# A change to a kernel

A Trainium2 kernel in raw Bass. Each change is traced through the code before it is run; then its result is given, and at the end why.

## The inputs

From the reference program:

~~~python
D_MODEL = 2048
BATCH = 1
SEQ = 512
DEPTH = 1
P_DIM = 256
CONV_CH = 1024
CONV_WIDTH = 31
ATTN_HEADS = 8
ATTN_HEAD_DIM = 64
ATTN_V_DIM = 2 * ATTN_HEAD_DIM
Q_BLOCK = 128
N_BRANCHES = 2
PEER_HEADS = 8
PEER_N_KEYS = 128
PEER_N_EXPERTS = PEER_N_KEYS * PEER_N_KEYS
PEER_KEY_DIM = 256
PEER_HALF = PEER_KEY_DIM // 2
PEER_TOPK = 16
TOKEN_BLOCK = 128
LN_EPS = 1e-5
ALPHA = (2.0 * DEPTH) ** 0.25
BETA = (8.0 * DEPTH) ** -0.25
COL_CONV = 2 * CONV_CH
COL_Q = ATTN_HEADS * 2 * ATTN_HEAD_DIM
COL_K = ATTN_HEADS * 2 * ATTN_HEAD_DIM
COL_V = ATTN_HEADS * ATTN_V_DIM
COL_GATE = N_BRANCHES * D_MODEL
IN_COLS = COL_CONV + COL_Q + COL_K + COL_V + COL_GATE
SPLITS = (COL_CONV, COL_CONV + COL_Q, COL_CONV + COL_Q + COL_K, COL_CONV + COL_Q + COL_K + COL_V)
kernel_name = "hybrid_conv_diffattn_peer_deepnorm"
~~~

The reference program's inputs, by name, type and shape:

~~~text
x: float32 [1, 512, 2048]
p: float32 [1, 1, 512, 256]
w_in: float32 [1, 2048, 9216]
b_gate: float32 [1, 4096]
conv_dw_w: float32 [1, 31, 1, 1024]
conv_dw_b: float32 [1, 1024]
conv_ln_g: float32 [1, 1024]
conv_ln_b: float32 [1, 1024]
conv_w_out: float32 [1, 1024, 2048]
attn_lambda_q1: float32 [1, 64]
attn_lambda_k1: float32 [1, 64]
attn_lambda_q2: float32 [1, 64]
attn_lambda_k2: float32 [1, 64]
attn_subln_g: float32 [1, 128]
attn_w_o: float32 [1, 1024, 2048]
w_out: float32 [1, 2048, 2048]
ln1_g: float32 [1, 2048]
ln1_b: float32 [1, 2048]
peer_w_q: float32 [1, 2048, 2048]
peer_sub_keys: float32 [1, 8, 2, 128, 128]
peer_u: float32 [1, 16384, 2048]
peer_v: float32 [1, 16384, 2048]
ln2_g: float32 [1, 2048]
ln2_b: float32 [1, 2048]
ple_w_proj: float32 [1, 256, 2048]
ple_w_gate: float32 [1, 2048, 2048]
ple_b_gate: float32 [1, 2048]
~~~

## The kernel

This version passes the check below. Parts that the changes do not touch are left out, as marked.

~~~python
from contextlib import ExitStack
import concourse.bass as bass
from concourse import mybir
P = 128
F32 = mybir.dt.float32
F32R = mybir.dt.float32r
U32 = mybir.dt.uint32
ALU = mybir.AluOpType
ACT = mybir.ActivationFunctionType
AX = mybir.AxisListType
D = 2048
T = 512
TT = T // P
KD = D // P
# ... lines 15 to 20 left out
ALPHA = 2.0 ** 0.25
# ... lines 22 to 28 left out
U5 = 128
# ... lines 30 to 39 left out
B7 = B6 + 2 * U6
B8 = B7 + 2 * U7
# ... lines 42 to 45 left out
TD = T - P
NP = PH * TOPK
RT = 64
# ... lines 49 to 52 left out
RING = 4
# ... lines 54 to 60 left out
V_LN1G, V_LN1B, V_LN2G, V_LN2B, V_PLEB, V_BG, V_SUB = 0, 16, 32, 48, 64, 80, 112
NPV = 113
def build(nc, ws, xT, pT, cpar, pvec, lamT, keysT, u_tab, v_tab, out):
    out2 = out.rearrange("b t d -> (b t) d")
    gate_sp = nc.dram_tensor("gate_spill", (2 * KD, P, T), F32).ap()
    x1_sp = nc.dram_tensor("x1_spill", (P, KD, T), F32).ap()
    gelu_sp = nc.dram_tensor("gelu_spill", (NK, P, TD), F32).ap()
    route_sp = nc.dram_tensor("route_spill", (NRT, P, NK * RT), F32).ap()
    with ExitStack() as ctx:
        def sem(name):
            return ctx.enter_context(nc.semaphore(name))
        KB = 1024
# ... lines 73 to 75 left out
        def at(name, offset, shape, dt=F32):
            n = 4
            for s in shape[1:]:
                n *= s
            assert offset + n <= size, (name, offset + n, size)
            return nc.alloc_sbuf_tensor_at(name, shape, dt, offset=base + offset)
        o_raw, o_whi, o_wlo, o_ahi, o_alo, o_r, o_s, o_c = [
            k * KB for k in (0, 16, 32, 48, 80, 112, 144, 176)]
        raw = at("raw", o_raw, [P, 2, 2, 1024])
        whi = at("whi", o_whi, [P, 4, 1024], F32R)
        wlo = at("wlo", o_wlo, [P, 4, 1024], F32R)
        ahi = at("ahi", o_ahi, [P, KD, T], F32R)
        alo = at("alo", o_alo, [P, KD, T], F32R)
        xin = at("xin", o_r, [P, KD, T])
        oThi = at("oThi", o_r, [P, NH, T], F32R)
        oTlo = at("oTlo", o_r + 16 * KB, [P, NH, T], F32R)
        res = at("res", o_r, [P, KD, T])
        gst = at("gst", o_r, [P, NK * RT])
        x1n = at("x1n", o_alo, [P, KD, T])
        urows = at("urows", o_s, [P, RING, D])
        vrows = at("vrows", o_alo, [P, RING, D])
        swhi = at("swhi", o_s, [P, NH, T], F32R)
        conv = at("conv", o_s + 16 * KB, [P, NH, T])
        swlo = at("swlo", o_s + 16 * KB, [P, NH, T], F32R)
        xwhi = [at(f"xwhi{i}", o, [P, 8, TD], F32R) for i, o in enumerate((o_s, o_ahi))]
        xwlo = [at(f"xwlo{i}", o + 12 * KB, [P, 8, TD], F32R) for i, o in enumerate((o_s, o_ahi))]
        yacc = at("yacc", o_s + 24 * KB, [P, D])
        phi = at("phi", o_ahi + 24 * KB, [P, 2, T], F32R)
        plo = at("plo", o_ahi + 28 * KB, [P, 2, T], F32R)
        eT = at("eT", o_s, [P, KD, T])
        c = [o_c]
        def small(name, shape, dt=F32):
            n = 4
            for s in shape[1:]:
                n *= s
            t = at(name, c[0], shape, dt)
            c[0] += (n + 31) // 32 * 32
            return t
        ident = small("ident", [P, P])
# ... lines 115 to 117 left out
        pv = small("pv", [P, NPV])
# ... lines 119 to 123 left out
        eps = small("eps", [P, 1])
# ... lines 125 to 139 left out
        o_after_ln = o_phase + 12 * KB
# ... lines 141 to 155 left out
        std = small("std", [P, T])
# ... lines 157 to 194 left out
        assert c[0] <= o_c
# ... lines 196 to 200 left out
        idxs = small("idxs", [P, RING, 8], U32)
        o_route = c[0]
        i1T = small("i1T", [P, TD])
        i2T = small("i2T", [P, TD])
        gT = small("gT", [P, TD])
        hot1 = small("hot1", [P, 2, 4, P])
        hot2w = small("hot2w", [P, 2, 4, P])
        o_route_end = max(c[0], o_route + 2 * 2 * 2 * TD * 4 + TD * 4)
        c[0] = o_route_end
        c[0] = max(c[0], o_after_ln + 8 * KB)
        hst = small("hst", [P, 2, TD])
        msum2 = at("msum2", c[0] - 3 * KB, [P, T])
        o_p = c[0]
        assert c[0] <= size
        c[0] = o_route
        hg = small("hg", [P, 2, 2, 2 * TD])
        wt = small("wt", [P, TD])
        assert c[0] <= o_route_end
        c[0] = o_p
        hot2 = at("hot2", c[0], [P, 2, 4, P])
        pin = small("pin", [P, 2, T])
        assert c[0] <= size
        c[0] = o_after_ln
        sig = small("sig", [P, 2, T])
        yT = small("yT", [P, 2, T])
        yn = small("yn", [P, 2, TT, P])
        assert c[0] <= size
# ... lines 228 to 234 stand in the diff
        par_in = sem("par_in")
        x_in = [sem(f"x_in{i}") for i in range(KD // 2)]
        const_ok = sem("const_ok")
        x_hi = sem("x_hi")
# ... lines 239 to 261 left out
        ln = [{n: sem(f"{n}{i}") for n in ("mean", "cent", "sqr", "sqr_used", "std_ok", "scaled", "affine", "hi_ok", "lo_ok", "sum")} for i in range(3)]
# ... lines 263 to 276 left out
        evac5 = sem("evac5")
        hot_ok = sem("hot_ok")
        hot_scaled = sem("hot_scaled")
        g_full = sem("g_full")
# ... lines 281 to 287 stand in the diff
        idx_ok = sem("idx_ok")
        rows_in = [sem(f"rows_in{i}") for i in range(RING)]
        dots_ok = sem("dots_ok")
        hd_gelu = sem("hd_gelu")
        yacc_ok = sem("yacc_ok")
        yacc_full = sem("yacc_full")
        yacc_used = sem("yacc_used")
        w_ok = sem("w_ok")
        evac6 = sem("evac6")
        p_in = sem("p_in")
        p_ok = sem("p_ok")
        evac7 = sem("evac7")
        evac8 = sem("evac8")
        y_ok = sem("y_ok")
        yT_full = sem("yT_full")
        yn_ok = sem("yn_ok")
        out_done = [sem("out_done0"), sem("out_done1")]
        block = ctx.enter_context(nc.Block())
        @block.sync
# ... lines 307 to 321 stand in the diff
            def load_gates(j, s):
                j = sp.snap(j)
                sp.dma_start(gl[:, s, 0], gate_sp[j]).then_inc(gl_in[s], 16)
                sp.dma_start(gl[:, s, 1], gate_sp[j + KD]).then_inc(gl_in[s], 16)
            sp.wait_ge(ln[0]["lo_ok"], NH)
# ... lines 327 to 330 left out
            with sp.Fori(0, U2 // 2 - 1) as i:
                for s in range(2):
                    load_unit(2 * i + (B2 // 2 + s), s)
                    nxt = sp.snap(2 * i + s + 2)
                    sp.wait_ge(mix_ok, 2 * i + s + 1)
                    load_gates(nxt, s)
# ... lines 337 to 345 left out
            with sp.Fori(0, U3 // 2 - 1) as i:
                for s in range(2):
                    load_unit(2 * i + (B3 // 2 + s), s)
                    nxt = sp.snap(2 * i + s + 2)
# ... lines 350 to 353 left out
            def spill_x1(q):
                sp.wait_ge(ln[1]["lo_ok"], 4 * q + 4)
                sp.dma_start(x1_sp[:, 4 * q:4 * q + 4], res[:, 4 * q:4 * q + 4]).then_inc(x1_out, 16)
# ... lines 357 to 360 left out
            with sp.Fori(1, U4 // 2) as i:
                for s in range(2):
                    load_unit(2 * i + (B4 // 2 + s), s)
            def expert_loads(first, n):
                with sp.Fori(0, n) as i:
# ... lines 366 to 377 left out
            def load_hg(k, s):
                k2 = sp.snap(k * 2)
                sp.dma_start(hg[:, s, 0].rearrange("p (c t) -> p c t", c=2),
                             gelu_sp[bass.ds(k2, 2)].rearrange("c p t -> p c t")).then_inc(hg_in[s], 16)
                kk = sp.snap(k * 2 * RT)
# ... lines 383 to 388 stand in the diff
            for k in range(2 * (64 - POST)):
                load_unit(B5 // 2 + 2 * POST + k, k % 2)
                if k == 1:
                    sp.wait_ge(tile_out, 64 * NRT)
# ... lines 393 to 404 stand in the diff
            def group_loads(g, first=False, hg_pairs=4):
                for k in range(8):
                    if first and k in (0, 2):
                        for s in range(2):
                            sp.wait_ge(gelu_out[s], 16 * (6 if k == 0 else U5 // 2))
                    if first and k == 0:
                        for pair in range(2):
# ... lines 412 to 417 stand in the diff
            group_loads(0, first=True)
            with sp.Fori(1, 14) as g:
                group_loads(g)
# ... lines 421 to 423 left out
            with sp.Fori(0, (U7 + U8) // 2 - 1) as i:
                for s in range(2):
                    load_unit(2 * i + (B7 // 2 + s), s)
            for s in range(2):
                sp.wait_ge(out_done[s], 16 * KD // 2)
        @block.gpsimd
        def _(pool):
            nc.gpsimd.memset(ones[:], 1.0)
            nc.gpsimd.memset(eps[:], EPS)
            nc.gpsimd.memset(ident[:], 0.0)
# ... lines 434 to 439 left out
            nc.gpsimd.affine_select(out=ident[:], in_=ident[:], compare_op=ALU.not_equal, fill=1.0,
# ... lines 441 to 444 left out
            def lo_part(b, s):
                pool.wait_ge(hi_done, b + 1)
                nc.gpsimd.tensor_tensor(wlo[:, s], raw[:, s // 2, s % 2], whi[:, s].bitcast(F32),
                                        ALU.subtract).then_inc(lo_done, 1)
# ... lines 449 to 462 left out
            pool.wait_ge(lo_done, B7)
            lo_parts(B7, NB - B7)
        @block.tensor
        def _(pe):
            def three(ps_out, hi, lo, xh, xl, first, last):
                pe.matmul(ps_out, hi, xh, start=first, stop=False)
                pe.matmul(ps_out, hi, xl, start=False, stop=False)
                return pe.matmul(ps_out, lo, xh, start=False, stop=last)
            def one_block(b, s, bank, half, wait_x=None, n=T):
                pe.wait_ge(lo_done, b + 1)
                for k in range(8):
                    kk = 8 * half + k
                    if wait_x is not None:
                        pe.wait_ge(wait_x, kk + 1)
                    t = slice(k * P, (k + 1) * P)
                    mm = three(ps[bank][:, 0:n], whi[:, s, t], wlo[:, s, t], ahi[:, kk, 0:n],
                               alo[:, kk, 0:n], kk == 0, kk == KD - 1)
                mm.then_inc(blk_done, 1)
            def norm_mean(i, total):
                pe.wait_ge(ln[i]["sum"], 1)
                pe.matmul(ps_x[:], ones[:], total[:], start=True, stop=True).then_inc(ln[i]["mean"], 1)
            def first_units(b, wait_x):
                for half in range(2):
                    pe.wait_ge(lo_done, b + half + 3)
                    for k in range(8):
# ... lines 488 to 495 stand in the diff
            def norm_var(i, n):
                for k in range(n):
                    pe.wait_ge(ln[i]["sqr"], k + 1)
                    mm = pe.matmul(ps_o[:], ones[:], sq[:, k % 2], start=(k == 0), stop=(k == n - 1))
                    mm.then_inc(ln[i]["sqr_used"], 1)
# ... lines 501 to 503 left out
            def scores(h, b):
# ... lines 505 to 508 left out
                for m in range(2):
                    r = slice(64 * m, 64 * m + 64)
                    mm = pe.matmul(ps_s[m][:, 0:(b + 1) * P], qT[r, b * P:(b + 1) * P],
                                   kT[r, 0:(b + 1) * P], start=True, stop=True)
                mm.then_inc(s_full, 1)
            def turn_v(h):
                pe.wait_ge(evac1, 8 * h + 5)
                for k in range(TT):
                    mm = pe.transpose(ps_o[:, k * P:(k + 1) * P], vT[:, k * P:(k + 1) * P], ident[:])
                mm.then_inc(vtr_full, 1)
            def turn_a(h, b):
# ... lines 520 to 522 left out
                for k in range(b + 1):
                    mm = pe.transpose(ps_t[b % 2][:, k * P:(k + 1) * P], aN[:, k * P:(k + 1) * P], ident[:])
                mm.then_inc(t_full, 1)
            def weigh_v(h, b):
# ... lines 527 to 529 left out
                for k in range(b + 1):
                    mm = pe.matmul(ps_o[:, b * P:(b + 1) * P], aT[:, b % 2, k * P:(k + 1) * P],
                                   vn[:, k], start=(k == 0), stop=(k == b))
                if b == TT - 1:
                    mm.then_inc(o_full, 1)
            def turn_o(h):
                pe.wait_ge(on_ok, h + 1)
                for k in range(TT):
                    mm = pe.transpose(ps_x[:, k * P:(k + 1) * P], on[:, k * P:(k + 1) * P], ident[:])
                mm.then_inc(oT_full, 1)
# ... lines 540 to 584 left out
            def branch_unit(j, s, wait_x=False):
                for half, (xh, xl) in enumerate(((swhi, swlo), (oThi, oTlo))):
                    pe.wait_ge(lo_done, 2 * j + (B2 + half + 1))
                    for k in range(8):
                        if wait_x and half == 0:
                            pe.wait_ge(ln[0]["lo_ok"], k + 1)
                        t = slice(k * P, (k + 1) * P)
                        w = 2 * s + half
                        mm = three(ps[w][:], whi[:, w, t], wlo[:, w, t], xh[:, k], xl[:, k], k == 0, k == 7)
                    mm.then_inc(blk_done, 1)
# ... lines 595 to 616 left out
            def key_scores(hc, s):
                pe.wait_ge(evac4, hc + 1)
                for a in range(TT):
                    mm = pe.matmul(ps_s[s][:, a * P:(a + 1) * P], qs[:, s, a * P:(a + 1) * P],
                                   keys[:, hc], start=True, stop=True)
                mm.then_inc(sc_full, 1)
# ... lines 623 to 632 left out
            pe.wait_ge(res_ok, KD)
# ... lines 634 to 639 left out
            def turn_picks():
                pe.wait_ge(picks_ok, 1)
                for dst, src in ((ps_s[0], gn), (ps_s[1], i1n), (ps_x, i2n)):
                    for a in range(TD // P):
                        mm = pe.transpose(dst[:, a * P:(a + 1) * P],
                                          src[:, a].rearrange("p h k -> p (h k)"), ident[:])
                mm.then_inc(picks_full, 1)
            def route(g, s):
                pe.wait_ge(hot_scaled, g + 1)
                pe.wait_ge(g_evac, g + 1)
                for k in range(4):
                    mm = pe.matmul(ps_g[s][:, k * P:(k + 1) * P], hot1[:, s, k], hot2w[:, s, k],
                                   start=True, stop=True)
                mm.then_inc(g_full, 1)
            def expert_step(i, g=None):
                for s in range(2):
                    pe.wait_ge(evac5, i * 2 + (s + 1))
                    for half in range(2):
                        one_block(i * 4 + (B5 + 2 * s + half), 2 * s + half, s, half, n=TD)
                        if g is not None:
                            route(g + (2 * s + half), half)
# ... lines 661 to 663 left out
            for q in range(4):
                for k in range(4):
                    mm = pe.transpose(ps[(2, 3, 6, 7)[q]][:, k * P:(k + 1) * P],
                                      res[:, 4 * q + k, TD:T], ident[:])
            mm.then_inc(x1t_full, 1)
            with pe.Fori(0, PRE) as i:
# ... lines 670 to 673 left out
            with pe.Fori(0, NRT) as t:
                t = pe.snap(t)
                with pe.Fori(0, 4) as i:
                    expert_step(8 * t + i + PRE, GT * t + 4 * i)
                with pe.Fori(4, 8) as i:
# ... lines 679 to 732 stand in the diff
                for a in range(TT):
                    mm = pe.transpose(ps_t[s][:, a * P:(a + 1) * P], yT[:, s, a * P:(a + 1) * P], ident[:])
                mm.then_inc(yT_full, 1)
            def ple_pair(i, second=False):
                for s in range(2):
                    pe.wait_ge(evac8, 2 * i + (s - 1))
# ... lines 739 to 749 stand in the diff
            turn_y(U8 - 1, 1)
        @block.scalar
        def _(act):
# ... lines 753 to 763 stand in the diff
                        act.wait_ge(ln[i]["sqr_used"], k - 1)
                    act.activation(sq[:, k % 2], src[:, k], ACT.Square).then_inc(ln[i]["sqr"], 1)
                act.wait_ge(ln[i]["sqr_used"], n)
                act.activation(std[:], ps_o[:], ACT.Sqrt, bias=eps[:], scale=1.0 / (n * P)
                               ).then_inc(ln[i]["std_ok"], 1)
            def norm_affine(i, n, dst, hi, func, gain, bias, between=None):
                for k in range(n):
                    if between is not None:
                        between(k)
                    act.wait_ge(ln[i]["scaled"], k + 1)
                    act.activation(dst[:, k], nrm[:, k % 2], func, bias=bias(k), scale=gain(k)
                                   ).then_inc(ln[i]["affine"], 1)
                    act.drain()
                    act.activation(hi[:, k], dst[:, k], ACT.Copy).then_inc(ln[i]["hi_ok"], 1)
            act.sem_inc(evac1, 2)
            act.sem_inc(evac5, 2)
# ... lines 780 to 783 left out
            for s in range(4):
                if s == 2:
                    for q in range(KD // 2):
# ... lines 787 to 793 stand in the diff
                act.wait_ge(max_ok, 4 * h + b + 1)
                n = (b + 1) * P
                for m in range(2):
                    e = act.activation(sc[:, m, 0:n], sc[:, m, 0:n], ACT.Exp, bias=nmx[:, m:m + 1],
                                       accum_out=sums[:, m:m + 1])
                act.drain().then_inc(exp_ok, 1)
            def take_aT(h, b):
                act.wait_ge(t_full, 4 * h + b + 1)
                n = (b + 1) * P
                act.copy(aT[:, b % 2, 0:n], ps_t[b % 2][:, 0:n]).then_inc(aT_ok, 1)
            def take_gate(g, bank, slot):
                act.activation(gout[:, slot], ps[bank][:], ACT.Sigmoid, bias=pv[:, bass.ds(g + V_BG, 1)]
# ... lines 806 to 813 left out
            def head(h, first=False):
                for n in range(16):
                    step(16 * h + n, n % 4)
                    if n == 4 and not first:
                        take_o(h - 1)
                    if n == 1:
                        act.mul(qT[:], ps[0][:], 0.125).then_inc(evac1, 1)
                    if n == 3:
                        act.copy(kT[:], ps[1][:]).then_inc(evac1, 1)
                    if n == 5:
                        act.copy(vT[:], ps[0][:]).then_inc(evac1, 1)
                        softmax_exp(h, 0)
                    if n == 6:
                        act.wait_ge(vtr_full, h + 1)
                        act.copy(vn[:].rearrange("p a b -> p (a b)"), ps_o[:]).then_inc(vn_ok, 1)
                    if n == 7:
                        act.copy(glu[:, W - 1:], ps[1][:]).then_inc(evac1, 1)
# ... lines 831 to 833 left out
                    if n == 9:
                        act.activation(sg[:], ps[0][:], ACT.Sigmoid).then_inc(evac1, 1)
# ... lines 836 to 886 left out
            with act.Fori(0, PH) as i:
                for s in range(4):
                    step(4 * i + (B4 + s), s)
                    if s % 2 == 1:
                        act.copy(qs[:, s // 2], ps[s // 2][:]).then_inc(evac4, 1)
# ... lines 892 to 901 left out
            def expert_step(i, first=False, scale=None, take=None):
                for s in range(4):
                    step(i * 4 + (B5 + s), s)
                    if s % 2 == 1:
# ... lines 906 to 908 left out
                        act.activation(hst[:, u], ps[u][:, 0:TD], ACT.Gelu_apprx_tanh).then_inc(evac5, 1)
# ... lines 910 to 915 left out
            def routing_tile(t, first=False):
# ... lines 917 to 927 left out
                with act.Fori(1, 3) as i:
# ... lines 929 to 934 left out
                with act.Fori(5, 8) as i:
                    expert_step(8 * t + i + PRE)
            act.wait_ge(x1t_full, 1)
            for q in range(4):
                act.copy(x1n[:, 4 * q:4 * q + 4, TD:T],
                         ps[(2, 3, 6, 7)[q]][:].rearrange("p (k d) -> p k d", k=4)).then_inc(x1n_ok, 1)
            expert_step(0, first=True)
            with act.Fori(1, PRE - 1) as i:
# ... lines 943 to 947 left out
            with act.Fori(1, NRT) as t:
                routing_tile(act.snap(t))
            with act.Fori(POST, 64) as i:
                expert_step(i)
            act.wait_ge(dots_ok, 1)
            act.activation(hd[:], hd[:], ACT.Gelu_apprx_tanh).then_inc(hd_gelu, 1)
# ... lines 954 to 970 stand in the diff
                    act.wait_ge(out_done[s], (m - s) * 8)
                act.copy(yn[:, s].rearrange("p a b -> p (a b)"), ps_t[s][:]).then_inc(yn_ok, 1)
                act.drain()
                act.dma_start(out2.rearrange("(a p) (j d) -> j p a d", p=P, d=P)[m], yn[:, s]
                              ).then_inc(out_done[s], 16)
            def ple_pair(i, first=False, last=False):
                for s in range(4):
                    b = 4 * i + (B8 + s)
                    if last:
                        act.wait_ge(blk_done, b + 1)
                    else:
                        step(b, s)
                    if s % 2 == 0 and not (first and s == 0):
                        m, ms = 2 * i + (s // 2 - 1), 1 - s // 2
                        take_y(m, ms, first and s == 2)
                    if s % 2 == 1:
# ... lines 987 to 993 stand in the diff
            take_y(U8 - 1, 1)
        @block.vector
        def _(dve):
# ... lines 997 to 999 left out
            dve.tensor_tensor(lamp[:], lamv[:, 0:4:2], lamv[:, 1:4:2], ALU.mult).then_inc(lam_prod, 1)
            dve.tensor_scalar(sub8[:], pv[:, V_SUB:V_SUB + 1], 1.0 - LAM0, None, ALU.mult)
            dve.wait_ge(lam_exp, 1)
            dve.tensor_tensor(nlam[:], lame[:, 1:2], lame[:, 0:1], ALU.subtract)
            dve.drain()
            dve.tensor_scalar(nlam[:], nlam[:], -LAM0, None, ALU.add)
            dve.wait_ge(const_ok, 1)
            dve.drain().then_inc(setup_ok, 1)
            for q in range(KD // 2):
                k = slice(2 * q, 2 * q + 2)
                dve.wait_ge(x_hi, q + 1)
                dve.tensor_tensor(alo[:, k], xin[:, k], ahi[:, k].bitcast(F32), ALU.subtract
                                  ).then_inc(x_pair, 2)
            def attention_weights(h, b):
# ... lines 1014 to 1016 left out
                for m in range(2):
                    st = dve.scalar_tensor_tensor(sc[:, m, 0:n], nd[:, T - n:], cur[:, C_SLOPE:C_SLOPE + 1],
                                                  ps_s[m][:, 0:n], ALU.mult, ALU.add)
                st.then_inc(s_free, 1)
                dve.drain()
                dve.tensor_reduce(nmx[:], sc[:, :, 0:n], AX.X, ALU.max, negate=True).then_inc(max_ok, 1)
# ... lines 1023 to 1031 left out
                dve.scalar_tensor_tensor(aN[:, 0:n], sc[:, 0, 0:n], rcp[:, 0:1], sc[:, 1, 0:n],
                                         ALU.mult, ALU.add).then_inc(a_ok, 1)
# ... lines 1034 to 1071 left out
            def norm(i, n, src, after):
                dve.drain().then_inc(ln[i]["sum"], 1)
                dve.wait_ge(ln[i]["mean"], 1)
                for k in range(n):
                    dve.scalar_tensor_tensor(src[:, k], ps_x[:], -1.0 / (n * P), src[:, k],
                                             ALU.mult, ALU.add).then_inc(ln[i]["cent"], 1)
                dve.wait_ge(ln[i]["std_ok"], 1)
                dve.reciprocal(rstd[:], std[:])
                dve.drain()
                for k in range(n + 1):
                    if k < n:
                        if k >= 2:
                            dve.wait_ge(ln[i]["affine"], k - 1)
                        dve.tensor_tensor(nrm[:, k % 2], src[:, k], rstd[:], ALU.mult
                                          ).then_inc(ln[i]["scaled"], 1)
                    if k >= 1:
                        dve.wait_ge(ln[i]["hi_ok"], k)
                        after(k - 1)
            def after_conv(k):
                dve.tensor_tensor(swlo[:, k], conv[:, k], swhi[:, k].bitcast(F32), ALU.subtract
                                  ).then_inc(ln[0]["lo_ok"], 1)
            norm(0, NH, conv, after_conv)
            with dve.Fori(0, U2 // 2) as i:
                for s in range(2):
                    dve.wait_ge(gl_in[s], 32 * i + 32)
                    dve.wait_ge(blk_done, 4 * i + (B2 + 2 * s + 2))
                    dve.tensor_tensor(gl[:, s, 0], gl[:, s, 0], ps[2 * s][:], ALU.mult)
                    dve.tensor_tensor(gl[:, s, 1], gl[:, s, 1], ps[2 * s + 1][:], ALU.mult).then_inc(evac2, 1)
# ... lines 1100 to 1104 left out
                    dve.tensor_tensor(alo[:, 2 * i + s], mt[:], ahi[:, 2 * i + s].bitcast(F32),
                                      ALU.subtract).then_inc(mix_ok, 1)
            def residual_pair(i, first=False):
                for s in range(2):
                    dve.wait_ge(xr_in[s], 16 * i + 16)
                    dve.wait_ge(blk_done, 4 * i + (B3 + 2 * s + 2))
                    dve.scalar_tensor_tensor(res[:, 2 * i + s], xr[:, s], ALPHA, ps[s][:],
                                             ALU.mult, ALU.add).then_inc(res_ok, 1)
# ... lines 1113 to 1120 left out
            def after_ln1(k):
                dve.tensor_tensor(alo[:, k], res[:, k], ahi[:, k].bitcast(F32), ALU.subtract
                                  ).then_inc(ln[1]["lo_ok"], 1)
# ... lines 1124 to 1187 left out
            last = TT - 1
# ... lines 1189 to 1207 left out
            def lo_part(b, s):
                dve.wait_ge(hi_done, b + 1)
                dve.tensor_tensor(wlo[:, s], raw[:, s // 2, s % 2], whi[:, s].bitcast(F32),
                                  ALU.subtract).then_inc(lo_done, 1)
# ... lines 1212 to 1238 left out
            dve.wait_ge(lo_done, DVE_LO)
# ... lines 1240 to 1252 left out
            def expert_weights(g, k, q):
# ... lines 1254 to 1256 left out
                dve.tensor_tensor(wt[:].rearrange("p (a t) -> p a t", a=NRT),
                                  hg[:, s, 0, (k % 2) * TD:(k % 2 + 1) * TD].rearrange("p (a t) -> p a t", a=NRT),
                                  hg[:, s, 1].rearrange("p (a c t) -> p c a t", a=NRT, c=2)[:, k % 2], ALU.mult)
# ... lines 1260 to 1262 left out
                dve.tensor_tensor(xwlo[q][:, k], wt[:], xwhi[q][:, k].bitcast(F32), ALU.subtract
                                  ).then_inc(w_ok, 1)
            def add_rows(n, m, s, first=False, more=True):
                dve.drain()
                dve.wait_ge(rows_in[s], 16 * m + (16 + 16 * NP // RING))
                w = hd[:, bass.ds(n, 1)]
                if first:
                    dve.tensor_scalar(yacc[:], vrows[:, s], w, None, ALU.mult)
                else:
                    dve.scalar_tensor_tensor(yacc[:], vrows[:, s], w, yacc[:], ALU.mult, ALU.add)
                dve.drain()
                if more:
                    name_rows(n + RING, s)
            for k in range(8):
                expert_weights(0, k, 0)
                if k >= 5:
                    lo_part(B6 + k - 5, k - 5)
            lo_part(B6 + 3, 3)
# ... lines 1281 to 1294 stand in the diff
                        if u == 0:
                            expert_weights(g + 1, 0, 1 - q)
                        if u < 7:
# ... lines 1298 to 1307 stand in the diff
                            ad = dve.tensor_tensor(r, r, p, ALU.add)
                    ad.then_inc(evac6, 1)
                    if last:
                        for n in range(2):
                            dve.drain()
                            if u == 0 and n == 0:
                                dve.tensor_copy(msum2[:, 0:TD], res[:, 0, 0:TD])
# ... lines 1315 to 1342 stand in the diff
            norm(2, KD, res, after_ln2)
            with dve.Fori(0, U8 // 2) as i:
                for s in range(2):
                    dve.wait_ge(evac8, 2 * i + s + 1)
                    dve.tensor_tensor(sig[:, s], sig[:, s], eT[:, 2 * i + s], ALU.mult)
                    dve.drain()
                    dve.tensor_tensor(yT[:, s], sig[:, s], res[:, 2 * i + s], ALU.add).then_inc(y_ok, 1)
def kernel(**inputs):
# ... lines 1351 to 1354 left out
    def units(w):
        return w.reshape(2, 8, P, -1, P).transpose(3, 2, 0, 1, 4).reshape(-1, P, 2, 1024)
    win = units(a["w_in"][0])
    conv_v, conv_g = win[0:8], win[8:16]
    q, k, v, gates = win[16:24], win[24:32], win[32:40], win[40:72]
    heads = [np.concatenate([q[h:h + 1], k[h:h + 1], v[h:h + 1], conv_v[h:h + 1], conv_g[h:h + 1],
                             gates[3 * h:3 * h + 3]]) for h in range(NH)]
    branch = np.stack([a[n][0].reshape(8, P, KD, P).transpose(2, 1, 0, 3).reshape(KD, P, 1024)
                       for n in ("conv_w_out", "attn_w_o")], axis=2)
# ... lines 1364 to 1371 stand in the diff
        return x.reshape(-1, P).T
    cols = [a["conv_dw_w"][0, :, 0].reshape(W, NH, P).transpose(2, 1, 0)]
    cols += [chunks(a[n][0])[:, :, None] for n in ("conv_dw_b", "conv_ln_g", "conv_ln_b")]
    cols.append(np.broadcast_to(slopes.astype(np.float32)[None, :, None], (P, NH, 1)))
    cols.append(np.zeros((P, NH, NCPAR - C_SLOPE - 1), np.float32))
    arrays = {
        "ws": ws,
        "xT": a["x"][0].T.reshape(KD, P, T).transpose(1, 0, 2),
        "pT": a["p"][0, 0].T.reshape(2, P, T).transpose(1, 0, 2),
# ... lines 1381 to 1388 left out
    order = ("ws", "xT", "pT", "cpar", "pvec", "lamT", "keysT", "u_tab", "v_tab")
# ... lines 1390 to 1396 left out
~~~

## The check

Each version is built for the chip and then run in the instruction-level simulator with its race detector on. The run must end, and the outputs must be finite and agree with the reference within bounds. A version can fail by a data race, a semaphore race, a deadlock, NaN or inf, wrong values, a read of memory that it has not written, or a refusal by the build. The simulator fills memory that was never written with NaN and refuses most reads of bytes that still belong to an earlier tile.

## Change 1, to the kernel above

~~~diff
--- before.py
+++ after.py
@@ -228,7 +228,7 @@
         ps = [ctx.enter_context(nc.psum_tensor(f"bank{i}", [P, T], F32)) for i in range(8)]
         ps_t, ps_s, ps_x, ps_o = ps[2:4], ps[4:6], ps[6], ps[7]
         ps_g = (ps[2], ps[4])
-        raw_in = [sem("raw_in0"), sem("raw_in1")]
+        raw_in = [sem(f"raw_in{i}") for i in range(4)]
         hi_done = sem("hi_done")
         lo_done = sem("lo_done")
         blk_done = sem("blk_done")
@@ -281,7 +281,7 @@
         g_evac = sem("g_evac")
         gelu_out = [sem("gelu_out0"), sem("gelu_out1")]
         tile_out = sem("tile_out")
-        x1_in = sem("x1_in")
+        x1_in = [sem(f"x1_in{i}") for i in range(4)]
         hg_in = [sem(f"hg_in{i}") for i in range(2)]
         x1t_full = sem("x1t_full")
         x1n_ok = sem("x1n_ok")
@@ -307,15 +307,18 @@
         def _(sp):
             def load_unit(u, s):
                 nxt = sp.snap(u + 2)
-                sp.wait_ge(lo_done, 2 * u + 2)
-                sp.dma_start(raw[:, s], ws[nxt]).then_inc(raw_in[s], 16)
+                for half in range(2):
+                    sp.wait_ge(lo_done, 2 * u + (half + 1))
+                    sp.dma_start(raw[:, s, half], ws[nxt, :, half]).then_inc(raw_in[2 * s + half], 16)
             sp.dma_start(par[:], cpar).then_inc(par_in, 16)
             sp.dma_start(pv[:], pvec).then_inc(par_in, 16)
             sp.dma_start(lamv[:], lamT).then_inc(par_in, 16)
-            sp.dma_start(raw[:, 0], ws[0]).then_inc(raw_in[0], 16)
+            for half in range(2):
+                sp.dma_start(raw[:, 0, half], ws[0, :, half]).then_inc(raw_in[half], 16)
             for q in range(KD // 2):
                 sp.dma_start(xin[:, 2 * q:2 * q + 2], xT[:, 2 * q:2 * q + 2]).then_inc(x_in[q], 16)
-            sp.dma_start(raw[:, 1], ws[1]).then_inc(raw_in[1], 16)
+            for half in range(2):
+                sp.dma_start(raw[:, 1, half], ws[1, :, half]).then_inc(raw_in[2 + half], 16)
             with sp.Fori(0, (U1 + U1T) // 2) as i:
                 for s in range(2):
                     load_unit(2 * i + s, s)
@@ -383,6 +386,8 @@
                 sp.dma_start(hg[:, s, 1].rearrange("p (a x) -> p a x", a=NRT),
                              route_sp[:, :, bass.ds(kk, 2 * RT)].rearrange("a p x -> p a x")
                              ).then_inc(hg_in[s], 16)
+            def load_res(q):
+                sp.dma_start(res[:, 4 * q:4 * q + 4], x1_sp[:, 4 * q:4 * q + 4]).then_inc(x1_in[q], 16)
             expert_loads(0, PRE)
             with sp.Fori(0, NRT) as t:
                 tile_loads(t)
@@ -393,12 +398,10 @@
                     sp.wait_ge(g_full, TD // 4)
                     for s in range(2):
                         sp.wait_ge(gelu_out[s], 16 * 4)
-                    sp.dma_start(pin[:], pT).then_inc(p_in, 16)
                 if k in (2, 4):
                     load_hg(k // 2 - 1, k // 2 - 1)
-                if k in (3, 5, 7, 11):
-                    q = (3, 5, 7, 11).index(k)
-                    sp.dma_start(res[:, 4 * q:4 * q + 4], x1_sp[:, 4 * q:4 * q + 4]).then_inc(x1_in, 16)
+                if k in (3, 7):
+                    load_res(k // 4)
                 if k in (9, 10):
                     sp.wait_ge(w_ok, 2 * (k - 7) - 2)
                     load_hg(k - 7, k - 9)
@@ -412,6 +415,10 @@
                             sp.wait_ge(w_ok, 6 + 2 * pair)
                             load_hg(4 + pair, pair)
                     load_unit(g * 8 + (B6 // 2 + k), k % 2)
+                    if first and k in (0, 2):
+                        load_res(2 + k // 2)
+                    if first and k == 6:
+                        sp.dma_start(pin[:], pT).then_inc(p_in, 16)
                     if k % 2 == 1 and k // 2 < hg_pairs:
                         sp.wait_ge(w_ok, g * 8 + (8 + k + 1))
                         load_hg(sp.snap(g * 4 + (6 + k // 2)), k // 2 % 2)
@@ -488,8 +495,8 @@
                         pe.wait_ge(wait_x, 8 * half + k + 1)
                         t, kk = slice(k * P, (k + 1) * P), 8 * half + k
                         for u in range(2):
-                            mm = three(ps[u][:], whi[:, 2 * u + half, t], wlo[:, 2 * u + half, t],
-                                       ahi[:, kk], alo[:, kk], kk == 0, kk == KD - 1)
+                            w = (b + 2 * u + half) % 4
+                            mm = three(ps[u][:], whi[:, w, t], wlo[:, w, t], ahi[:, kk], alo[:, kk], kk == 0, kk == KD - 1)
                             if k == 7 and u == 0:
                                 mm.then_inc(blk_done, 1)
                 mm.then_inc(blk_done, 2)
@@ -679,54 +686,55 @@
                     expert_step(8 * t + i + PRE)
             with pe.Fori(POST, 64) as i:
                 expert_step(i)
-            def value_group(g, q):
+            def turn_rows():
+                pe.wait_ge(yacc_ok, 1)
+                for q in range(4):
+                    for k in range(4):
+                        d = slice((4 * q + k) * P, (4 * q + k + 1) * P)
+                        mm = pe.transpose(ps[4 + q][:, k * P:(k + 1) * P], yacc[:, d], ident[:])
+                mm.then_inc(yacc_full, 1)
+            def value_group(g, q, last=False):
                 for u in range(8):
                     pe.wait_ge(evac6, g * 8 + (u + 1))
                     for half in range(2):
                         b, s = g * 16 + (B6 + 2 * u + half), 2 * (u % 2) + half
+                        bank = 2 * ((u + 1) % 2) + half
+                        if u == 1 and half == 0:
+                            pe.wait_ge(evac5, 2 + U5)
                         pe.wait_ge(lo_done, b + 1)
                         for k in range(8):
                             if u == 0 and half == 0:
                                 pe.wait_ge(w_ok, g * 8 + (k + 1))
                             t = slice(k * P, (k + 1) * P)
-                            mm = three(ps[s][:, 0:TD], whi[:, s, t], wlo[:, s, t],
+                            mm = three(ps[bank][:, 0:TD], whi[:, s, t], wlo[:, s, t],
                                        xwhi[q][:, k], xwlo[q][:, k], k == 0, k == 7)
                         mm.then_inc(blk_done, 1)
-            pe.wait_ge(evac5, 2 + U5)
+                    if last and u == 5:
+                        turn_rows()
             pe.wait_ge(g_evac, 2 + TD // 4)
-            with pe.Fori(0, 8) as i:
+            with pe.Fori(0, 7) as i:
                 for q in range(2):
                     value_group(2 * i + q, q)
-            def project(n, first_bank, after=None):
-                pe.wait_ge(lo_done, B7 + n + 1)
+            value_group(14, 0)
+            value_group(15, 1, last=True)
+            def project(n, b, banks, after=None):
+                pe.wait_ge(lo_done, b + 1)
                 for j in range(4):
-                    if n == 1:
-                        pe.wait_ge(yacc_used, j + 1)
+                    if n % 2 == 1 and j == 2:
+                        pe.wait_ge(evac7, 4 * n - 2)
                     for k in range(2):
                         t = slice((2 * j + k) * P, (2 * j + k + 1) * P)
-                        mm = three(ps[first_bank + j][:], whi[:, n, t], wlo[:, n, t],
+                        mm = three(ps[banks[j]][:], whi[:, b % 4, t], wlo[:, b % 4, t],
                                    phi[:, k], plo[:, k], k == 0, k == 1)
                     if j == 1 and after is not None:
                         after()
                 mm.then_inc(blk_done, 1)
-            def mean_of_x2():
-                pe.wait_ge(evac7, 8)
-                norm_mean(2, msum2)
             pe.wait_ge(evac6, 2 + U6)
+            pe.wait_ge(yacc_used, 1)
             pe.wait_ge(p_ok, 1)
-            project(0, 0)
-            pe.wait_ge(yacc_ok, 1)
-            for q in range(4):
-                for k in range(4):
-                    d = slice((4 * q + k) * P, (4 * q + k + 1) * P)
-                    mm = pe.transpose(ps[4 + q][:, k * P:(k + 1) * P], yacc[:, d], ident[:])
-            mm.then_inc(yacc_full, 1)
-            project(1, 4)
-            pe.wait_ge(evac7, 4)
-            project(2, 0, after=mean_of_x2)
+            project(0, B7, (0, 1, 2, 3), after=lambda: norm_mean(2, msum2))
             norm_var(2, KD)
-            pe.wait_ge(evac7, 12)
-            project(3, 2)
+            project(1, B7 + 1, (4, 5, 0, 1))
             def turn_y(m, s):
                 pe.wait_ge(y_ok, m + 1)
                 pe.wait_ge(yn_ok, m + 1)
@@ -739,11 +747,14 @@
                     for half in range(2):
                         one_block(4 * i + (B8 + 2 * s + half), 2 * s + half, s, half)
                         if second and s == 0:
+                            pe.wait_ge(evac7, KD)
                             turn_y(half, half)
                         elif half == 0:
                             turn_y(2 * i + (s - 1), 1 - s)
-            first_units(B8, ln[2]["lo_ok"])
-            pe.wait_ge(evac7, KD)
+            pe.wait_ge(evac7, 8)
+            first_units(B7 + 2, ln[2]["lo_ok"])
+            project(2, B7 + 6, (4, 5, 6, 7))
+            project(3, B7 + 7, (2, 3, 4, 5))
             ple_pair(1, second=True)
             with pe.Fori(2, U8 // 2) as i:
                 ple_pair(i)
@@ -753,11 +764,12 @@
             def hi_part(b, s, unit=None):
                 nxt = b + AHEAD
                 act.wait_ge(blk_done, b + 1)
-                act.wait_ge(raw_in[s // 2], unit)
+                act.wait_ge(raw_in[s], unit)
                 act.activation(whi[:, s], raw[:, s // 2, s % 2], ACT.Copy).then_inc(hi_done, 1)
             def step(b, s):
                 hi_part(b, s, (b - s) * 4 + 32)
             def norm_squares(i, n, src):
+                act.activation(std[:, 0:1], eps[:], ACT.Sqrt)
                 for k in range(n):
                     act.wait_ge(ln[i]["cent"], k + 1)
                     if k >= 2:
@@ -787,7 +799,7 @@
                         act.wait_ge(x_in[q], 16)
                         act.activation(ahi[:, 2 * q:2 * q + 2], xin[:, 2 * q:2 * q + 2], ACT.Copy
                                        ).then_inc(x_hi, 1)
-                act.wait_ge(raw_in[s // 2], 16)
+                act.wait_ge(raw_in[s], 16)
                 act.activation(whi[:, s], raw[:, s // 2, s % 2], ACT.Copy).then_inc(hi_done, 1)
             act.wait_ge(setup_ok, 1)
             def softmax_exp(h, b):
@@ -954,17 +966,20 @@
             with act.Fori(0, U6 // 2) as i:
                 for s in range(4):
                     step(4 * i + (B6 + s), s)
-            def take_e(n, first_bank):
+            def take_e(n, banks):
                 for j in range(4):
-                    act.copy(eT[:, 4 * n + j], ps[first_bank + j][:]).then_inc(evac7, 1)
-            for n in range(3):
-                step(B7 + n, n)
-                take_e(n, 4 * (n % 2))
+                    act.copy(eT[:, 4 * n + j], ps[banks[j]][:]).then_inc(evac7, 1)
+            step(B7, 0)
+            take_e(0, (0, 1, 2, 3))
             norm_squares(2, KD, res)
+            step(B7 + 1, 1)
+            take_e(1, (4, 5, 0, 1))
+            def next_weights(k):
+                if k == 12:
+                    step(B7 + 2, 2)
             norm_affine(2, KD, res, ahi, ACT.Identity,
                         lambda k: pv[:, V_LN2G + k:V_LN2G + k + 1], lambda k: pv[:, V_LN2B + k:V_LN2B + k + 1],
-                        between=lambda k: step(B7 + 3, 3) if k == 4 else None)
-            take_e(3, 2)
+                        between=next_weights)
             def take_y(m, s, first=False):
                 act.wait_ge(yT_full, m + 1)
                 if not first:
@@ -987,7 +1002,19 @@
                         u = s // 2
                         act.activation(sig[:, u], ps[u][:], ACT.Sigmoid,
                                        bias=pv[:, bass.ds(2 * i + (V_PLEB + u), 1)]).then_inc(evac8, 1)
-            ple_pair(0, first=True)
+            for s in range(2):
+                if s == 0:
+                    step(B7 + 3, 3)
+                act.wait_ge(blk_done, B7 + 6)
+                act.activation(sig[:, s], ps[s][:], ACT.Sigmoid, bias=pv[:, V_PLEB + s:V_PLEB + s + 1]
+                               ).then_inc(evac8, 1)
+            for s in range(2):
+                step(B7 + 4 + s, s)
+            step(B7 + 6, 2)
+            take_e(2, (4, 5, 6, 7))
+            step(B7 + 7, 3)
+            take_e(3, (2, 3, 4, 5))
+            take_y(0, 0, first=True)
             with act.Fori(1, U8 // 2 - 1) as i:
                 ple_pair(i)
             ple_pair(U8 // 2 - 1, last=True)
@@ -1281,14 +1308,9 @@
             dve.wait_ge(blk_done, B6)
             for n in range(RING):
                 name_rows(n, n)
-            dve.wait_ge(p_in, 16)
-            dve.tensor_copy(phi[:], pin[:])
-            dve.drain()
-            dve.tensor_tensor(plo[:], pin[:], phi[:].bitcast(F32), ALU.subtract).then_inc(p_ok, 1)
             dve.wait_ge(hd_gelu, 1)
             dve.tensor_tensor(hd[:], hd[:], gd[:], ALU.mult)
-            dve.wait_ge(x1_in, 64)
-            def add_values(g, q, first=False, last=False):
+            def add_values(g, q, first=False, second=False, last=False):
                 for u in range(8):
                     ahead = not last or u < 6
                     if not last:
@@ -1298,10 +1320,12 @@
                             expert_weights(g + 1, u + 1, 1 - q)
                     if ahead:
                         lo_part(g * 16 + (B6 + 2 * u + 4), 2 * u % 4)
+                    if first and u % 2 == 0:
+                        dve.wait_ge(x1_in[u // 2], 16)
                     dve.wait_ge(blk_done, g * 16 + (B6 + 2 * u + 2))
                     for n in range(2):
                         r = res[:, 2 * u + n, 0:TD]
-                        p = ps[2 * (u % 2) + n][:, 0:TD]
+                        p = ps[2 * ((u + 1) % 2) + n][:, 0:TD]
                         if first:
                             ad = dve.scalar_tensor_tensor(r, r, ALPHA, p, ALU.mult, ALU.add)
                         else:
@@ -1315,28 +1339,37 @@
                             else:
                                 dve.tensor_tensor(msum2[:, 0:TD], msum2[:, 0:TD], res[:, 2 * u + n, 0:TD], ALU.add)
                     if first:
-                        for n in range(max(0, 2 * (u - 3)), 2 * (u - 2) if 3 <= u < 7 else 0):
+                        for n in range(max(0, 2 * (u - 3)), 2 * (u - 2) if 3 <= u else 0):
                             add_rows(n, n // RING, n % RING, first=(n == 0))
-                    else:
-                        add_rows(8 * g + u, 2 * g + u // RING, u % RING, more=not (last and u >= RING))
+                    elif second:
+                        for n in range(10 + u + min(u, 2), 11 + u + min(u + 1, 2)):
+                            add_rows(n, n // RING, n % RING)
+                    elif not last or u < 4:
+                        add_rows(8 * g + (4 + u), 2 * g + (1 + u // RING), u % RING, more=not last)
+                    if last and u == 3:
+                        dve.drain().then_inc(yacc_ok, 1)
+                    if last and u == 4:
+                        dve.wait_ge(p_in, 16)
+                        dve.tensor_copy(phi[:], pin[:])
+                        dve.drain()
+                        dve.tensor_tensor(plo[:], pin[:], phi[:].bitcast(F32), ALU.subtract).then_inc(p_ok, 1)
+                    if last and u == 6:
+                        dve.wait_ge(yacc_full, 1)
+                        for n in range(4):
+                            r = res[:, 4 * n:4 * n + 4, TD:T]
+                            dve.scalar_tensor_tensor(r, r, ALPHA, ps[4 + n][:].rearrange("p (k t) -> p k t", k=4),
+                                                     ALU.mult, ALU.add)
+                        dve.drain().then_inc(yacc_used, 1)
+                        dve.tensor_reduce(msum2[:, TD:T], res[:, :, TD:T].rearrange("p k t -> p t k"), AX.X, ALU.add)
                     if ahead:
                         lo_part(g * 16 + (B6 + 2 * u + 5), (2 * u + 1) % 4)
             add_values(0, 0, first=True)
-            add_values(1, 1)
+            add_values(1, 1, second=True)
             with dve.Fori(1, 7) as i:
                 for q in range(2):
                     add_values(2 * i + q, q)
             add_values(14, 0)
             add_values(15, 1, last=True)
-            dve.drain().then_inc(yacc_ok, 1)
-            dve.wait_ge(yacc_full, 1)
-            for q in range(4):
-                r = res[:, 4 * q:4 * q + 4, TD:T]
-                ya = dve.scalar_tensor_tensor(r, r, ALPHA, ps[4 + q][:].rearrange("p (k t) -> p k t", k=4),
-                                              ALU.mult, ALU.add)
-                ya.then_inc(yacc_used, 1)
-            dve.drain()
-            dve.tensor_reduce(msum2[:, TD:T], res[:, :, TD:T].rearrange("p k t -> p t k"), AX.X, ALU.add)
             def after_ln2(k):
                 dve.tensor_tensor(alo[:, k], res[:, k], ahi[:, k].bitcast(F32), ALU.subtract
                                   ).then_inc(ln[2]["lo_ok"], 1)
@@ -1364,8 +1397,9 @@
     u = a["peer_u"][0].reshape(NK, NK, 2, 8, P).transpose(1, 4, 2, 3, 0).reshape(-1, P, 2, 1024)
     vv = a["peer_v"][0].reshape(NK, 16, 8, 8, 2, P).transpose(1, 3, 0, 4, 2, 5).reshape(-1, P, 2, 1024)
     wp = a["ple_w_proj"][0].reshape(2, P, 2, 2, 4, P).transpose(2, 1, 3, 4, 0, 5).reshape(-1, P, 2, 1024)
+    wg = units(a["ple_w_gate"][0])
     ws = np.concatenate(heads + [gates[FIRST_GATE_TAIL:], branch, units(a["w_out"][0]),
-                                 units(a["peer_w_q"][0]), u, vv, wp, units(a["ple_w_gate"][0])])
+                                 units(a["peer_w_q"][0]), u, vv, wp[:1], wg[:2], wp[1:], wg[2:]])
     assert ws.shape == (NU, P, 2, 1024)
     slopes = 2.0 ** (-8.0 * np.arange(1, NH + 1) / NH)
     def chunks(x):
~~~

### Trace

1. The hunks in order.
- `raw_in` grows from two to four semaphores, `x1_in` from one to four.
- `load_unit` and the two opening loads split each unit into halves.
- `load_res(q)` takes over the `x1_sp` reloads, two of them moving into `group_loads(0)`; the `pin` load moves to k == 6 there.
- `first_units` picks slot `(b + 2 * u + half) % 4`.
- PE: `turn_rows`, banks swapped in `value_group`, `project(n, b, banks)`, and projects 2 and 3 moved behind `first_units(B7 + 2, ...)`.
- ACT: waits on `raw_in[s]`, a Sqrt into `std[:, 0:1]`, new `take_e` order, `next_weights`, and an unrolled first gate pair.
- DVE: `phi`/`plo` and the yacc fold move inside `add_values`, where the row adds get a new order.
- Host: `ws` ends with `wp[:1], wg[:2], wp[1:], wg[2:]`.

2. Does `raw_in[s]` count right? Each half slot gets 16 per unit. `step(b, s)` waits `(b - s) * 4 + 32`; b = 0 needs the second load, 32, and b = 4 needs 48. At `step(B7 + 4 + s, s)` and `step(B7 + 7, 3)`, b − s = B7 + 4, a multiple of 4. `load_unit` refills half 0 after `lo_done` reaches 2u+1, when block 2u has been read by both the hi and lo copies. Counts agree.

3. Host order against blocks. `wp[0]` is B7, B7+1; `wg[0:2]` is B7+2..B7+5; `wp[1]` is B7+6, B7+7; `wg[2]` starts at B7+8. `project(2, B7 + 6, ...)` and `project(3, B7 + 7, ...)` match, and `ple_pair(1)` begins at B8+4 = B7+8. `first_units(B7 + 2)` uses slots 2, 3 for u = 0 and 0, 1 for u = 1, as loaded. Its increments are 1, 1 and 2, reaching B7+6, which is what the sigmoids wait for.

4. Residual reloads: can DVE and SP block each other? DVE waits `x1_in[u // 2]` at u = 0, 2, 4, 6, for chunks 4q..4q+3. q = 0, 1 are issued before the groups. q = 2 follows the k = 0 unit load, which needs `lo_done` B6+2, given by the lo parts before `add_values`. q = 3 follows k = 2, needing B6+6, given by `lo_part` at u = 0. Both come before u = 4 and u = 6, so no cycle.

5. Value banks. u = 0 now writes banks 2, 3 and u = 1 writes 0, 1; DVE reads `ps[2 * ((u + 1) % 2) + n]`, the same pair. Bank 2 was a routing bank, closed by `pe.wait_ge(g_evac, 2 + TD // 4)`; banks 0, 1 by `evac5` at u == 1. Reuse: the wait `g * 8 + (u + 1)` fits an initial credit of 2, though the line granting it is left out.

6. Row adds. Group 0 covers n = 0..9 over u = 3..7. Group 1: u = 0 gives 10, 11; u = 1 gives 12, 13; u = 2 gives 14; u = 7 gives 19. Group 2 starts at 20, group 15 adds 124..127 for u < 4. The `m` argument is n // 4 throughout. Row 127 is named by group 14, u = 7. All 128 appear once.

7. Yacc turn. DVE increments `yacc_ok` after a drain at u == 3; PE waits for it after u = 5, and DVE waits `yacc_full` at u == 6. PE's block for u = 6 has its lo parts from u = 5, already issued. The transposes write banks 4..7, while the value banks are 0..3. `pe.wait_ge(yacc_used, 1)` then guards `norm_mean` on bank 6 and `project(1)` on 4, 5.

8. Projection banks. `project(0)` fills 0..3; `project(1)` fills 4, 5, then waits `evac7` 2 before 0, 1. `first_units` waits `evac7` 8 before 0, 1. `project(2)` takes 4..7; banks 6, 7 were last read in the norm, finished before `lo_ok` reached 16. `project(3)` takes 2, 3, then waits 10 before 4, 5. No bank conflict.

9. Tail progress. `next_weights` at k == 12 waits `blk_done` B7+3, the first half of `first_units`, which needs `lo_ok` 8 and `lo_done` B7+5. ACT has finished k = 0..11 and `step(B7, 0)` supplied B7+4. That can proceed. `step(B7 + 3, 3)` waits B7+4, reached in half 1. The `ple_pair(1)` turns wait `evac7` 16 before banks 2, 3. No deadlock.

10. What does moving projects 2 and 3 do to their moving operand? They still read `phi[:, k], plo[:, k]`. `phi = at("phi", o_ahi + 24 * KB, ...)` is 4 KiB at 72..76 KiB, `plo` at 76..80 KiB, and `ahi` spans 48..80 KiB at 2 KiB per chunk. Hence `phi` is exactly `ahi[:, 12:14]` and `plo` is `ahi[:, 14:16]`. No hunk moves them.

11. When are those chunks written? `norm_affine(2, KD, res, ahi, ...)` runs `act.activation(hi[:, k], dst[:, k], ACT.Copy)` for k = 0..15. `project(0)` and `project(1)` finish before that: ACT's `step(B7 + 1, 1)` waits `blk_done` B7+2 first. In the removed order, `step(B7 + 3, 3)` at k == 4 held ACT until `project(3)` was complete, so chunk 12 came after every read of `phi`. The new hold at k == 12 waits only for a gate block.

12. Can `project(2)` run before the overwrite? PE issues it after `first_units`, whose second half waits `ln[2]["lo_ok"]` up to 16. Each `lo_ok` follows `hi_ok`, so `ahi[:, 15]` is already written. The Trainium skill's TensorE page says matmuls start and complete in program order. So on every schedule, projects 2 and 3 multiply the `wp[1]` weights by the last four normalised `x2` chunks instead of the PLE input. `eT[:, 8:16]` is wrong, and `yT` chunks 8..15 take `sig * eT` from it.

13. Would that show as a race or an unwritten read? The overwrite is ordered after the first two projections by `blk_done`, and before the last two by `hi_ok` then `lo_ok`. The bytes are written, finite and F32R under both names. Neither detector has cause; the numbers simply differ, and half the output columns are affected.

14. The early `std[:, 0:1]` write precedes the `cent` wait. For norm 2, ACT has passed `blk_done` B7+1, so the row adds are over. What overlays `std` around norms 0 and 1 lies in left-out lines, so no finding rests on it. The operands are legal for ScalarE.

15. Weighing: the counts, banks and waits hold in the printed lines. The one certain fault is the clobbered `phi`/`plo`, met on every schedule, ordered and finite. The forecast is that the run should end and disagree with the reference in the second half of the model columns. A race through `std` is a lesser possibility.

Verdict before the run: it gives wrong values (chance of passing: 3 in 100).

### Result

The version read memory that it had not written, or went out of bounds.

~~~text
RuntimeError: Attempt to read data for sbuf tensor phi_70 (id: 28) accessed memory that's potentially conflicting with
  - ahi_52 (line 81, 
~~~

## Trying a fix

Steps 10 to 12 found this: `phi` and `plo` occupy `ahi[:, 12:16]`, which `norm_affine` fills before `project(2)`. The message names `phi_70` against `ahi_52` and is cut after "line 81". Both need bytes untouched until `project(3)`: yacc's 8 KiB, under `eT[:, 12:16]`, after `yacc_full`.

~~~diff
--- before.py
+++ after.py
@@ -101,6 +101,6 @@
         xwlo = [at(f"xwlo{i}", o + 12 * KB, [P, 8, TD], F32R) for i, o in enumerate((o_s, o_ahi))]
         yacc = at("yacc", o_s + 24 * KB, [P, D])
-        phi = at("phi", o_ahi + 24 * KB, [P, 2, T], F32R)
-        plo = at("plo", o_ahi + 28 * KB, [P, 2, T], F32R)
+        phi = at("phi", o_s + 24 * KB, [P, 2, T], F32R)
+        plo = at("plo", o_s + 28 * KB, [P, 2, T], F32R)
         eT = at("eT", o_s, [P, KD, T])
         c = [o_c]
@@ -1349,11 +1349,10 @@
                     if last and u == 3:
                         dve.drain().then_inc(yacc_ok, 1)
-                    if last and u == 4:
+                    if last and u == 6:
+                        dve.wait_ge(yacc_full, 1)
                         dve.wait_ge(p_in, 16)
                         dve.tensor_copy(phi[:], pin[:])
                         dve.drain()
                         dve.tensor_tensor(plo[:], pin[:], phi[:].bitcast(F32), ALU.subtract).then_inc(p_ok, 1)
-                    if last and u == 6:
-                        dve.wait_ge(yacc_full, 1)
                         for n in range(4):
                             r = res[:, 4 * n:4 * n + 4, TD:T]
~~~

`yacc_full` puts the new writes after the transposes of `yacc`. `take_e(0)` to `take_e(2)` write `eT[:, 0:12]`, below the new place; `take_e(3)` overwrites it only after `step(B7 + 7, 3)` has seen `project(3)` finish. `p_ok` still arrives before anything that DVE needs from `project(0)`, and no space is added. The remaining risk is a second fault in the new tail, or a left-out use of these bytes or of `pin`. Chance of passing: 84 in 100.

The patched version passed the check.

The run confirms the new place for `phi` and `plo` under the simulator; the patched version was not run on a chip. The patch cures the fault: `project(2)` and `project(3)` read the PLE input again, with the new block order kept. It gives up an overlap: the copies at u == 4 could run before the turn of `yacc`, and now wait for `yacc_full` at u == 6. No hunk was tested alone.

## Why change 1 failed

The rule comes from the check's own text: the simulator refuses most reads of bytes that still belong to an earlier tile, here a read under one tensor's name of bytes last written under another's. The message gives no instruction; the read is likely the first matmul of `project(2)`.

Before the change, `step(B7 + 3, 3) if k == 4` waited for `blk_done` B7+4, the end of the last project, so chunk 12 was written later.

A chip would be harmed: the code's order gives `eT[:, 8:16]` products with normalised `x2` in place of `pin` (not run).

The trace in hindsight. Step 13 went wrong: "Neither detector has cause; the numbers simply differ". It tested only for a race and for bytes never written, and took written, ordered, finite bytes as readable under any name. The check's own text says the simulator "refuses most reads of bytes that still belong to an earlier tile". `at("phi", o_ahi + 24 * KB, ...)` and `at("ahi", o_ahi, ...)` are two tensors, and the last writer of those bytes is `ahi`, so the read stops the run before any output is compared. Wrong values are what would follow without that check. Step 15's forecast that "the run should end" fell with step 13.

Step 7 has a small slip: the lo parts for u = 6 are issued by `lo_part(g * 16 + (B6 + 2 * u + 4), ...)` and its partner at u = 4, not u = 5. The conclusion there stands. The doubt about `std` in steps 14 and 15 concerns a line that the patched version leaves alone, and that version passed.

To carry over. When a change moves a read of a tensor that shares bytes with another, find the last writer of those bytes before the read; if it wrote under the other name, this simulator refuses most such reads before wrong values can be compared.
